# A change to a kernel

A Trainium2 kernel in raw Bass. Each change is traced through the code before it is run; then its result is given, and at the end why.

## The inputs

From the reference program:

~~~python
D_MODEL = 2048
BATCH = 1
SEQ = 256
DEPTH = 1
DEC_BATCH = 8
DEC_SEQ = 16
PAST_LEN = 512
CHUNK = 64
CONV_WIDTH = 4
RMS_EPS = 1e-6
SSM_INNER = D_MODEL
SSM_HEAD_DIM = 64
SSM_HEADS = SSM_INNER // SSM_HEAD_DIM
SSM_GROUPS = 4
SSM_HEADS_PER_GROUP = SSM_HEADS // SSM_GROUPS
SSM_STATE = 128
SSM_CONV_DIM = SSM_INNER + 2 * SSM_GROUPS * SSM_STATE
LRU_WIDTH = D_MODEL
LRU_BLOCKS = 16
LRU_BLOCK_WIDTH = LRU_WIDTH // LRU_BLOCKS
LRU_C = 8.0
N_EXPERT_GROUPS = 4
EXPERTS_PER_GROUP = 8
N_EXPERTS = N_EXPERT_GROUPS * EXPERTS_PER_GROUP
TOP_K = 2
EXPERT_FF = D_MODEL // 4
MOE_BLOCK = 256
PLE_DIM = 256
OFF_Z = SSM_INNER
OFF_XBC = OFF_Z + SSM_CONV_DIM
OFF_DT = OFF_XBC + SSM_HEADS
OFF_GY = OFF_DT + LRU_WIDTH
OFF_XL = OFF_GY + LRU_WIDTH
OFF_GM = OFF_XL + D_MODEL
IN_DIM = OFF_GM + D_MODEL
kernel_name = 'hybrid_ssd_rglru_hiermoe_stream_step'
~~~

The reference program's inputs, by name, type and shape:

~~~text
x_prompt: float32 [1, 256, 2048]
x_sample: float32 [8, 16, 2048]
state_ssm: float32 [1, 8, 32, 64, 128]
state_ssm_conv: float32 [1, 8, 3, 3072]
state_lru: float32 [1, 8, 2048]
state_lru_conv: float32 [1, 8, 3, 2048]
p_prompt: float32 [1, 1, 256, 256]
p_sample: float32 [1, 8, 16, 256]
g_mix: float32 [1, 2048]
w_in: float32 [1, 2048, 13344]
conv_m_w: float32 [1, 4, 3072]
conv_m_b: float32 [1, 3072]
dt_bias: float32 [1, 32]
a_log: float32 [1, 32]
d_skip: float32 [1, 32]
g_ssm: float32 [1, 2048]
w_out_m: float32 [1, 2048, 2048]
conv_r_w: float32 [1, 4, 2048]
conv_r_b: float32 [1, 2048]
w_lru_a: float32 [1, 16, 128, 128]
b_lru_a: float32 [1, 2048]
w_lru_x: float32 [1, 16, 128, 128]
b_lru_x: float32 [1, 2048]
lru_lambda: float32 [1, 2048]
w_out_r: float32 [1, 2048, 2048]
w_o: float32 [1, 2048, 2048]
g_ffn: float32 [1, 2048]
w_router_group: float32 [1, 2048, 4]
b_router_group: float32 [1, 4]
w_router_expert: float32 [1, 2048, 32]
b_router_expert: float32 [1, 32]
w_exp_gate: float32 [1, 32, 2048, 512]
w_exp_up: float32 [1, 32, 2048, 512]
w_exp_down: float32 [1, 32, 512, 2048]
g_ple: float32 [1, 2048]
w_ple_gate: float32 [1, 2048, 2048]
w_ple: float32 [1, 256, 2048]
g_final: float32 [2048]
~~~

## The kernel

This version passes the check below. Parts that the changes do not touch are left out, as marked.

~~~python
import concourse.bass as bass
from concourse import mybir
from contextlib import ExitStack
PARAM_DMAS, CONSTS = 12, 14
SSD_LINKS, LRU_LINKS = 50, 23
D = 2048
KC = D // 128
SEQ, NSEQ, SLEN = 256, 8, 16
T = SEQ + NSEQ * SLEN
NT = T // 128
HEADS, HP, NST, GROUPS = 32, 64, 128, 4
HPG = HEADS // GROUPS
XBC = D + 2 * GROUPS * NST
TAPS = 4
HIST = TAPS - 1
PADDED = HIST + SEQ + NSEQ * (HIST + SLEN)
CONV = PADDED - HIST
S0 = SEQ + HIST
SPAD = SLEN + HIST
OFF_Z, OFF_X = 0, D
OFF_B, OFF_C = OFF_X + D, OFF_X + D + GROUPS * NST
OFF_DT = OFF_X + XBC
OFF_GY = OFF_DT + HEADS
OFF_XL = OFF_GY + D
OFF_GM = OFF_XL + D
OFF_GR = OFF_GM + D
EG, EPG = 4, 8
NE = EG * EPG
FF = D // 4
FC = FF // 128
SLOTS = 64
PASSES = T // SLOTS
PAIRS = NE // 2
PLE = 256
EPS = 1e-6
SLAB = 256
SLABF = KC * SLAB
BIG = 1.0e30
P_GMIX, P_GFFN, P_GPLE, P_GSSM = 0, 16, 32, 48
P_BA, P_BX, P_LAM, P_CB = 64, 80, 96, 112
P_CW = 152
P_CR = P_CW + TAPS * 24
P_ROWS = P_CR + TAPS * 16
NCONV = 40
C_DT, C_CUM, C_DD, C_DDF = 0, 3, 6, 9
def hybrid_stream_step(nc, a, outs, scr):
    fp32, i32, bf16 = mybir.dt.float32, mybir.dt.int32, mybir.dt.bfloat16
    ALU, ACT, AX = mybir.AluOpType, mybir.ActivationFunctionType, mybir.AxisListType
    ds = bass.ds
    (y_p, y_s, ssm_p, sconv_p, lru_p, lconv_p, ssm_s, sconv_s, lru_s, lconv_s) = outs
    acum_d, y_d = scr
    ctx = ExitStack()
    with ctx:
        arena = ctx.enter_context(nc.sbuf_tensor("arena", [128, 53200], fp32))
        banks = [ctx.enter_context(nc.psum_tensor(f"bank{i}", [128, 512], fp32)) for i in range(8)]
        def sem(name):
            return ctx.enter_context(nc.semaphore(name))
        class Region:
            def __init__(self, start, size):
                self.at, self.end = start, start + size
            def take(self, n, parts=128):
                self.at += n
                assert self.at <= self.end, (self.at, self.end)
                return arena[0:parts, self.at - n:self.at]
        def v3(ap, x):
            return ap.rearrange("p (x y) -> p x y", x=x)
        RING, RA, RY, RH, RT = 0, 6 * SLABF, 6 * SLABF + 6144, 6 * SLABF + 2 * 6144, 6 * SLABF + 3 * 6144
        slot = [arena[:, s * SLABF:(s + 1) * SLABF] for s in range(6)]
        slab = [v3(s, KC) for s in slot]
        xnT = v3(arena[:, RA:RA + 6144], KC)
        x_res = v3(arena[:, RA:RA + 6144], NT)
        Y = v3(arena[:, RY:RY + 6144], KC)
        H = v3(arena[:, RH:RH + 6144], KC)
        x_in = v3(arena[:, RH:RH + 6144], NT)
        hist_rows = arena[0:NSEQ * HIST, RY:RY + XBC + D]
        keep = Region(RT, 4040)
        ident = keep.take(128)
        ones = keep.take(128)
        before = keep.take(128)
        causal = v3(keep.take(256), 2)
        stream_of = keep.take(NSEQ)
        pcol = keep.take(384)
# ... lines 83 to 90 left out
        sm = keep.take(256)
# ... lines 92 to 109 left out
        BT, CT = rh.take(T), rh.take(T)
# ... lines 111 to 127 left out
        nrm = [slot[4][:, 0:D], slot[4][:, D:2 * D], arena[:, under.at:under.at + D]]
# ... lines 129 to 140 left out
        n_tr, n_evac = sem("n_tr"), sem("n_evac")
# ... lines 142 to 162 left out
        xn2T = Y
        GATE_AT, UP_AT, DOWN_AT = 2 * SLABF, 4 * SLABF, 0
# ... lines 165 to 168 left out
        L = v3(rr.take(NT * 36), NT)
# ... lines 170 to 183 left out
        pweight = v3(rr.take(2 * NT), 2)
# ... lines 185 to 193 left out
        pT = v3(arena[:, RH:RH + 2 * T], 2)
        p_in = v3(arena[:, RH + 5376:RH + 5376 + NT * PLE], NT)
        assert NT * PLE == 768
        w_ple_sb = v3(slot[2], 2)
        gsig = [arena[:, RH + 2048 + 256 * i:RH + 2304 + 256 * i] for i in range(2)]
        gfin = slot[3][:, 0:D]
        yfin = [slot[3][:, D:2 * D], slot[4][:, 0:D], slot[4][:, D:2 * D]]
        cg = [slot[i][:, h * D:(h + 1) * D] for i in (0, 1, 5) for h in range(2)]
        gffn_in = sem("gffn_in")
        router_in, r_mm, r_lt, r_exp, r_step = sem("router_in"), sem("r_mm"), sem("r_lt"), sem("r_exp"), sem("r_step")
# ... lines 204 to 213 left out
        mch, dn_free, p_loaded, ple_step, f_rc = sem("mch"), sem("dn_free"), sem("p_loaded"), sem("ple_step"), sem("f_rc")
        comb_in, comb_done = [sem(f"comb_in{n}") for n in range(2 * NT)], sem("comb_done")
        ple_in, p_T, p_evac = sem("ple_in"), sem("p_T"), sem("p_evac")
        ple_mm, ple_sig, ple_done = sem("ple_mm"), sem("ple_sig"), sem("ple_done")
        pslab = [sem("pslab0"), sem("pslab1")]
        f_sq, f_ms, f_rt, f_ok = sem("f_sq"), sem("f_ms"), sem("f_rt"), sem("f_ok")
        f_out = [sem(f"f_out{t}") for t in range(NT)]
        gfin_in = sem("gfin_in")
        w_in = a["w_in"]
        def staging(n):
            return nrm[n % 3]
        def cols(w, at):
            return w[0, :, ds(at, SLAB)].rearrange("(k p) c -> p k c", p=128)
        class Chain:
            def __init__(self, eng, s):
                self.eng, self.s, self.base, self.k = eng, s, 0, 0
            def __call__(self, ins):
                self.k += 1
                ins.then_inc(self.s, 1)
                self.eng.wait_ge(self.s, self.base + self.k)
            def loop(self, i, per):
                self.start = self.base + self.k
                self.base, self.k = self.start + i * per, 0
            def end(self, trips, per):
                assert self.k == per, self.k
                self.base, self.k = self.start + trips * per, 0
        def ridx_col(k, t):
            return ridx[:, k * NT + t:k * NT + t + 1]
        def spread(ap, n):
            return ap.unsqueeze(len(ap.shape)).broadcast_to(list(ap.shape) + [n])
        def spread_mid(ap, n):
            return ap.unsqueeze(1).broadcast_to([ap.shape[0], n] + list(ap.shape[1:]))
        def streams(ap):
            return ap[:, SEQ:T].rearrange("p (b t) -> p b t", t=SLEN)
        def pstreams(ap):
            return ap[:, S0:PADDED].rearrange("p (b t) -> p b t", t=SPAD)
# ... lines 250 to 256 left out
        def _(sp):
# ... lines 258 to 262 left out
            def load_slab(parity, w, at, used, count):
                sp.wait_ge(used, count)
                sp.sem_inc(wait_stop, 1)
                sp.dma_start(slab[parity], cols(w, at)).then_inc(slab_loaded[parity], 16)
# ... lines 267 to 308 left out
            def load_part(e, i):
                dst, name = experts[i]
                w = a[name][0, ds(e, 1), :, :]
                if i < 2:
                    w = w.rearrange("o (p k) c -> p (o k) c", p=128)
                else:
                    w = w.rearrange("o (h p c) d -> p (o h) c d", h=2, p=128)
                    dst = dst.rearrange("p (h c) d -> p h c d", h=2)
                sp.dma_start(dst, w).then_inc(ew_loaded[i], 16)
            def load_expert(e, n):
                for i in range(3):
                    sp.wait_ge(e_step, n * 4 + (1, 2, 4)[i])
                    load_part(e, i)
# ... lines 322 to 331 left out
            sp.wait_ge(pass_ready, 1)
            n_pass = sp.value_load(npass_i[0:1, 0:1], min_val=1, max_val=PASSES)
            with sp.Fori(1, n_pass * NE) as n:
                sp.wait_ge(comb_done, (n // NE) * (2 * NT) + 2 * NT + 1)
                sp.sem_inc(wait_stop, 1)
                load_expert(n % NE, n)
            sp.wait_ge(e_step, n_pass * (4 * NE) + 2)
            sp.sem_inc(wait_stop, 1)
            sp.dma_start(w_ple_sb, a["w_ple"][0].rearrange("(k p) c -> p k c", p=128)).then_inc(ple_in, 16)
            sp.dma_start(gfin, a["g_final"].partition_broadcast(128)).then_inc(gfin_in, 16)
            with sp.Fori(0, 4) as i:
                for s in range(2):
                    sp.wait_ge(comb_done, n_pass * (2 * NT) + 2 * s + 3)
                    sp.sem_inc(wait_stop, 1)
                    sp.wait_ge(ple_mm, 6 * i + 3 * s + 1)
                    sp.sem_inc(wait_stop, 1)
                    sp.dma_start(slab[s], cols(a["w_ple_gate"], i * 512 + s * SLAB)).then_inc(pslab[s], 16)
            for t in range(NT):
                sp.wait_ge(f_ok, t + 1)
                dst = y_p[0, t * 128:(t + 1) * 128, :] if t < 2 else y_s.rearrange("b s d -> (b s) d")
                sp.dma_start(dst, yfin[t]).then_inc(f_out[t], 16)
        @block.gpsimd
        def _(pool):
            pool.memset(slot[5][:, 0:384], 0.0).then_inc(consts_ready, 1)
            pool.memset(ident, 0.0).then_inc(consts_ready, 1)
            pool.memset(ones, 1.0).then_inc(consts_ready, 1)
            pool.memset(convmem[:, :, 0:HIST], 0.0).then_inc(consts_ready, 1)
            pool.dma_start(hist_rows[:, 0:XBC], a["state_ssm_conv"][0].rearrange("b k c -> (b k) c")).then_inc(hist_in, 16)
            pool.dma_start(hist_rows[:, XBC:XBC + D], a["state_lru_conv"][0].rearrange("b k c -> (b k) c")).then_inc(hist_in, 16)
            pool.dma_start(sm[:, 0:128], a["state_lru"][0].rearrange("b (c p) -> (b c) p", p=128)).then_inc(hist_in, 16)
            pool.wait_ge(consts_ready, 4)
            pool.affine_select(out=ident, in_=ident, compare_op=ALU.not_equal, fill=1.0, base=0,
# ... lines 364 to 386 left out
            def load_h0(jj, parity):
                pool.dma_start(h0[parity], a["state_ssm"][0].rearrange("b (c h) p n -> (h p) c b n", h=2)[:, ds(jj, 1)].rearrange("q o b n -> q (o b) n")
                               ).then_inc(h0_loaded[parity], 16)
# ... lines 390 to 392 left out
            def store_h(jj, parity):
                pool.wait_ge(hn_done, jj + 2)
                pool.dma_start(ssm_s[0].rearrange("b (c h) p n -> (h p) c b n", h=2)[:, ds(jj, 1)].rearrange("q o b n -> q (o b) n"),
                               h0[parity]).then_inc(hn_stored, 16)
                pool.wait_ge(hn_stored, jj * 16 + 16)
# ... lines 398 to 405 left out
            for t in range(NT):
                src = a["x_prompt"][0, t * 128:(t + 1) * 128, :] if t < 2 else a["x_sample"].rearrange("b s d -> (b s) d")
                pool.dma_start(x_res[:, t, :], src).then_inc(x_again, 16)
            for t in range(NT):
                src = a["p_prompt"][0, 0, t * 128:(t + 1) * 128, :] if t < 2 else a["p_sample"][0].rearrange("b s d -> (b s) d")
# ... lines 411 to 417 left out
            pool.tensor_copy(ones_b, ones).then_inc(bf_ready, 1)
            pool.iota(ie32, pattern=[[1, NE]], base=0, channel_multiplier=0, allow_small_or_imprecise_dtypes=True).then_inc(consts_ready, 1)
            pool.iota(ir32, pattern=[[-1, NE]], base=100, channel_multiplier=0, allow_small_or_imprecise_dtypes=True).then_inc(consts_ready, 1)
            pool.wait_ge(pass_ready, 1)
            n_pass = pool.value_load(npass_i[0:1, 0:1], min_val=1, max_val=PASSES)
            with pool.Fori(0, n_pass) as p:
                for h in range(2):
                    pool.wait_ge(yrow_out[h], p * (16 * NE) + 16 * NE + 1)
                pool.wait_ge(e_step, p * (4 * NE) + 4 * NE + 4)
                for n in range(2 * NT):
                    if n == 0:
                        pool.wait_ge(comb_done, p * (2 * NT) + 2 * NT + 1)
                        pool.sem_inc(wait_stop, 1)
                    pool.indirect_dma_start(out=cg[n], out_offset=None, in_=y_d[:, :],
                                            in_offset=bass.IndirectOffsetOnAxis(ap=ridx_col(n % 2, n // 2), axis=0)).then_inc(comb_in[n], 16)
        @block.scalar
        def _(act):
            A = nc.scalar.activation
# ... lines 436 to 441 left out
            n = 0
            def rows(src, at, count):
                done = 0
                while done < count:
                    r = at + done
                    m = min(count - done, 128 - r % 128)
                    act.dma_start(prow[r % 128:r % 128 + m, r // 128, :], src[done:done + m, :]).then_inc(params_in, 16)
                    done += m
                    nonlocal n
                    n += 1
# ... lines 452 to 454 left out
            def square_tile(n, src, to):
                A(to, src, ACT.Square, accum_out=sm[:, ss_c + n:ss_c + n + 1]).then_inc(n_sq, 1)
                act.wait_ge(n_ms, n + 1)
                A(sm[:, rt_c + n:rt_c + n + 1], sm[:, ms_c + n:ms_c + n + 1], ACT.Sqrt).then_inc(n_rt, 1)
# ... lines 459 to 474 left out
            def to_padded(n, nconv, m):
                act.wait_ge(proj_done, n + 3)
                act.wait_ge(conv_done, nconv + 1)
                bank, r = banks[m % 2], raw[m % 2]
                A(r[:, HIST:S0], bank[:, 0:SEQ], ACT.Copy)
                A(pstreams(r)[:, :, HIST:SPAD], streams(bank[:, 0:T]), ACT.Copy).then_inc(proj_free, 1)
            def history():
                for b in range(2):
                    act.wait_ge(hist_T, b + 1)
                    A(convmem[:, 20 * b:20 * b + 20, HIST:27], v3(banks[6 + b][:, 0:480], 20), ACT.Copy).then_inc(hist_evac, 1)
                act.wait_ge(hist_T, 3)
                A(lru_h0, v3(banks[3][:, 0:128], NSEQ), ACT.Copy).then_inc(hist_evac, 1)
# ... lines 487 to 503 left out
                def silu(m):
                    act.wait_ge(conv_done, 6 * g + m + 3)
                    c = acc[m % 2]
                    A(conv_out[m][:, 0:SEQ], c[:, 0:SEQ], ACT.Silu)
                    A(streams(conv_out[m]), pstreams(c)[:, :, 0:SLEN], ACT.Silu).then_inc(silu_done, 1)
# ... lines 509 to 582 left out
            def x_columns(b):
                act.wait_ge(wo_done, 3 * b + 3)
                for t in range(NT):
                    if b:
                        act.wait_ge(x_sq, 3 * (b - 1) + t + 1)
                    A(xtok[2][:, t * SLAB:(t + 1) * SLAB], x_res[:, t, b * SLAB:(b + 1) * SLAB], ACT.Square,
                      accum_out=ssq[:, t, b:b + 1]).then_inc(x_sq, 1)
                for c in range(2):
                    k = 2 * b + c
                    act.wait_ge(xT_tr, k + 1)
                    A(xn2T[:, k, :], banks[4 + c][:, 0:T], ACT.Identity, scale=pcol[:, P_GFFN + k:P_GFFN + k + 1]).then_inc(xT_evac, 1)
            act.wait_ge(p_T, 1)
            A(pT[:, 0, :], banks[6][:, 0:T], ACT.Copy).then_inc(p_evac, 1)
            A(pT[:, 1, :], banks[3][:, 0:T], ACT.Copy).then_inc(p_evac, 1)
            for b in range(8):
                x_columns(b)
            act.wait_ge(x_ms, 1)
            A(rcol[:, 20, :], rcol[:, 19, :], ACT.Sqrt).then_inc(x_rt, 1)
            act.wait_ge(r_mm, 1)
            A(lgT, banks[7][0:36, 0:T], ACT.Copy).then_inc(lg_out, 1)
            act.wait_ge(x_rstd, 1)
            for t in range(NT):
                act.wait_ge(x_sq, 8 * NT)
                A(v3(xtok[t], KC), x_res[:, t, :].rearrange("p (m k) -> p k m", k=KC), ACT.Identity,
                  scale=rstd3[:, t:t + 1]).then_inc(xtok_ready, 1)
            act.wait_ge(r_lt, 1)
            A(ge, ge, ACT.Exp).then_inc(r_exp, 1)
            act.wait_ge(r_lt, 2)
            A(rcol[:, 8, :], rcol[:, 8, :], ACT.Exp).then_inc(r_exp, 1)
            act.wait_ge(pass_ready, 1)
            n_pass = act.value_load(npass_i[0:1, 0:1], min_val=1, max_val=PASSES)
            with act.Fori(0, n_pass) as p:
                act.wait_ge(comb_done, p * (2 * NT) + 2 * NT + 1)
                with act.Fori(0, PAIRS) as q:
                    for x in range(2):
                        E = p * NE + 2 * q + x
# ... lines 619 to 629 left out
                            act.dma_start(y_d[ds((2 * q + x) * SLOTS, SLOTS), :].rearrange("s (j h c) -> h s j c", j=2, h=2)[h],
                                          yrow[h * SLOTS:(h + 1) * SLOTS, :, :]).then_inc(yrow_out[h], 16)
            for t in range(NT):
                act.wait_ge(comb_done, n_pass * (2 * NT) + 2 * t + 3)
                if t == 2:
                    act.wait_ge(n_tr, 16)
                square_tile(NT + t, x_res[:, t, :], nrm[t % 2])
            with act.Fori(0, 4) as i:
                for n in range(6):
                    act.wait_ge(ple_mm, 6 * i + n + 4)
                    act.wait_ge(ple_done, 6 * i + n + 5)
                    A(gsig[n % 2], banks[n][:, 0:SLAB], ACT.Sigmoid).then_inc(ple_sig, 1)
            act.wait_ge(gfin_in, 16)
            for t in range(NT):
                act.wait_ge(ple_done, 18 + 6 + 4 + t)
                A(yfin[t], x_res[:, t, :], ACT.Square, accum_out=sm[:, t:t + 1]).then_inc(f_sq, 1)
                act.wait_ge(f_ms, t + 1)
                A(sm[:, 8 + t:9 + t], sm[:, 4 + t:5 + t], ACT.Sqrt).then_inc(f_rt, 1)
            for t in range(NT):
                act.wait_ge(f_out[t], 16)
            act.wait_ge(tails_stored, 96)
            act.wait_ge(pst_stored, 16 * GROUPS + 1)
            act.wait_ge(hn_stored, 16 * KC)
        @block.vector
        def _(dve):
            V = nc.vector
            link = Chain(dve, dch)
            TT, TS, STT = V.tensor_tensor, V.tensor_scalar, V.scalar_tensor_tensor
            for started in (y_done, hn_done, l_done, gu_done):
                dve.sem_inc(started, 1)
            dve.sem_inc(comb_done, 2 * NT + 1)
            dve.sem_inc(conv_done, 2)
            dve.sem_inc(n_evac, 4)
            dve.sem_inc(y_free, 1)
            dve.sem_inc(mix_done, 2)
            dve.sem_inc(ple_done, 6)
            V.memset(ss_acc, 0.0)
            def norm_stats(n):
                dve.wait_ge(n_sq, n + 1)
                TS(sm[:, ms_c + n:ms_c + n + 1], sm[:, ss_c + n:ss_c + n + 1], 1.0 / D, EPS, ALU.mult, ALU.add).then_inc(n_ms, 1)
                dve.wait_ge(n_rt, n + 1)
                V.reciprocal(sm[:, rstd_c + n:rstd_c + n + 1], sm[:, rt_c + n:rt_c + n + 1]).then_inc(n_rc, 1)
            def norm_scale(n, src, to):
                dve.wait_ge(n_rc, n + 1)
                TS(to, src, sm[:, rstd_c + n:rstd_c + n + 1], None, ALU.mult).then_inc(n_scaled, 1)
            def norm_evict(n, gain, dst, t):
                for b in range(4):
                    dve.wait_ge(n_tr, 4 * n + b + 1)
                    TT(dst[:, 4 * b:4 * b + 4, t * 128:(t + 1) * 128], v3(banks[b][:, :], 4),
                       spread(pcol[:, gain + 4 * b:gain + 4 * b + 4], 128), ALU.mult).then_inc(n_evac, 1)
            dlink = Chain(dve, dt_link)
            dve.wait_ge(consts_ready, CONSTS)
            dlink(TT(sel, ident[:, 0:32], ident[:, 32:64], ALU.add))
            dlink(TT(sel, sel, ident[:, 64:96], ALU.add))
            TT(sel, sel, ident[:, 96:128], ALU.add).then_inc(dt_sel, 1)
            dve.wait_ge(ptr_done, 1)
            dlink(V.tensor_copy(pcol[:, 0:16], banks[6][:, 0:16]))
# ... lines 687 to 869 left out
            R = lambda c: rcol[:, c, :]
# ... lines 871 to 894 left out
            def first_of(oh, vals, top, cand):
                link(TT(oh, vals, spread(top, NE), ALU.is_equal))
                link(TT(oh, oh, spread_mid(ir32, NT), ALU.mult))
                link(V.tensor_reduce(cand, oh, AX.X, ALU.max))
                link(TT(oh, oh, spread(cand, NE), ALU.is_equal))
# ... lines 900 to 905 left out
            def next_pick(q):
                for t in range(NT):
                    last = TT(pick[:, t, :].rearrange("p (e s) -> p e s", s=SLOTS),
                              spread(rankm[:, t, ds(q * 2, 2)] if not isinstance(q, int) else rankm[:, t, 2 * q:2 * q + 2], SLOTS),
                              spread_mid(iota64, 2), ALU.is_equal)
                last.then_inc(pick_ready, 1)
            def xe_columns(n, b):
                dve.wait_ge(xe_tr, n * 4 + b + 2)
                TT(xe[:, 4 * b:4 * b + 4, :], v3(banks[4 + b % 2][:, :], 4),
                   spread(gffn_p[:, 4 * b:4 * b + 4], 128), ALU.mult).then_inc(xe_evac, 1)
# ... lines 916 to 949 left out
            with dve.Fori(0, n_pass) as p:
# ... lines 951 to 960 left out
                def expert_pair(q):
                    next_pick((q + 1) % PAIRS)
                    for x in range(2):
                        E = p * NE + 2 * q + x
                        dve.wait_ge(e_step, 4 * E + 4 + 2)
                        dve.wait_ge(gu_act, E + 2)
                        TT(v3(hrow[x], 2), v3(hrow[x], 2), banks[2 * x + 1][:, 0:FF // 2].rearrange("p (m c) -> p c m", c=2),
                           ALU.mult).then_inc(h_mul, 1)
                        if x == 1:
                            for b in range(4):
                                xe_columns(p * PAIRS + q + 1, b)
                        dve.wait_ge(h_tr, E + 1)
                        dve.wait_ge(e_step, 4 * E + 4)
                        V.tensor_copy(hid[x], v3(banks[2 * x + 1][:, FF // 2:FF], FC)).then_inc(gu_done, 1)
                dve.sem_inc(wait_stop, 1)
                with dve.Fori(0, PAIRS - 1) as q:
                    expert_pair(q)
                dve.wait_ge(pick_ready, p * PAIRS + PAIRS)
                dve.sem_inc(wait_stop, 1)
                mlink(TS(rankm, rankm, float(SLOTS), None, ALU.subtract))
                dve.sem_inc(wait_stop, 1)
                expert_pair(PAIRS - 1)
                for n in range(2 * NT):
                    k, t = n % 2, n // 2
                    dve.wait_ge(comb_in[n], p * 16 + 16)
                    STT(x_res[:, t, :], cg[n], pweight[:, k, t:t + 1], x_res[:, t, :], ALU.mult, ALU.add).then_inc(comb_done, 1)
                    dve.wait_ge(comb_done, p * (2 * NT) + 2 * NT + n + 2)
                mlink.end(1, 13)
            for t in range(NT):
                norm_stats(NT + t)
                norm_scale(NT + t, x_res[:, t, :], nrm[t % 2])
                norm_evict(NT + t, P_GPLE, xn2T, t)
            with dve.Fori(0, 4) as i:
                for n in range(6):
                    dve.wait_ge(ple_sig, 6 * i + n + 1)
                    xr = x_res[:, n % 3, ds(i * 512 + (n // 3) * SLAB, SLAB)]
                    TT(gsig[n % 2], gsig[n % 2], banks[n][:, SLAB:2 * SLAB], ALU.mult).then_inc(ple_step, 1)
                    dve.wait_ge(ple_step, 6 * i + n + 1)
                    TT(xr, xr, gsig[n % 2], ALU.add).then_inc(ple_done, 1)
            for t in range(NT):
                dve.wait_ge(f_sq, t + 1)
                TS(sm[:, 4 + t:5 + t], sm[:, t:t + 1], 1.0 / D, EPS, ALU.mult, ALU.add).then_inc(f_ms, 1)
                dve.wait_ge(f_rt, t + 1)
                V.reciprocal(sm[:, 12 + t:13 + t], sm[:, 8 + t:9 + t]).then_inc(f_rc, 1)
                dve.wait_ge(f_rc, t + 1)
                STT(yfin[t], x_res[:, t, :], sm[:, 12 + t:13 + t], gfin, ALU.mult, ALU.mult).then_inc(f_ok, 1)
        @block.tensor
        def _(pe):
            mm, tr = nc.tensor.matmul, nc.tensor.transpose
            pe.sem_inc(proj_done, 2)
            for started in (y_mm, l_mm, xe_tr):
                pe.sem_inc(started, 1)
            pe.sem_inc(mix_mm, 2)
            pe.sem_inc(wo_mm, 3)
            pe.sem_inc(ple_mm, 3)
            pe.sem_inc(e_step, 4)
            pe.wait_ge(consts_ready, CONSTS)
            pe.wait_ge(gmix_in, 16)
            tr(banks[6][:, 0:16], prow[0:16, 0, :], ident[0:16, 0:16]).then_inc(ptr_done, 1)
            def norm_T(n, src):
                pe.wait_ge(n_scaled, n + 1)
                for b in range(4):
                    pe.wait_ge(n_evac, 4 * n + b + 1)
                    for q in range(4):
                        last = tr(banks[b][:, 128 * q:128 * q + 128], src[:, (4 * b + q) * 128:(4 * b + q + 1) * 128], ident)
                    last.then_inc(n_tr, 1)
            for t in range(NT):
                norm_T(t, staging(t))
            def history_and_params():
                pe.wait_ge(hist_in, 16 * 3)
                for b in range(2):
                    for c in range(20):
                        last = tr(banks[6 + b][:, 24 * c:24 * c + 24], hist_rows[:, (20 * b + c) * 128:(20 * b + c + 1) * 128], ident[0:24, 0:24])
                    last.then_inc(hist_T, 1)
                tr(banks[3][:, 0:128], sm[:, 0:128], ident).then_inc(hist_T, 1)
                pe.wait_ge(params_in, 16 * PARAM_DMAS)
                for b in range(3):
                    last = tr(banks[2][:, 128 * b:128 * b + 128], prow[:, b, :], ident)
                last.then_inc(ptr_done, 1)
            def dt_partial():
                pe.wait_ge(dt_loaded, 16)
                for k in range(KC // 4):
                    for j in range(4):
                        last = mm(banks[4][32 * j:32 * j + HEADS, 0:T], w_dt[:, 4 * k + j, :], xnT[:, 4 * k + j, :],
                                  start=(k == 0), stop=(k == KC // 4 - 1))
                last.then_inc(dt_part, 1)
            def dt_sum():
                pe.wait_ge(dt_sel, 2)
                mm(banks[5][0:HEADS, 0:T], sel, dt4, start=True, stop=True).then_inc(dt_done, 1)
            def dt_columns():
                pe.wait_ge(dt_step, 5)
                for n, (src, t) in enumerate([(dtT, 0), (dtT, 1), (dtT, 2), (cumT, 0), (cumT, 1), (cumT, 2),
                                              (ddT, 0), (ddT, 1), (ddT, 2), (ddfT, 0)]):
                    last = tr(banks[5][:, 32 * n:32 * n + 32], src[:, t * 128:(t + 1) * 128], ident[0:32, 0:32])
                last.then_inc(dt_tr, 1)
            def ssd_group(g):
                opening = {0: history_and_params, 1: dt_partial, 2: dt_sum, 4: dt_columns} if isinstance(g, int) else {}
                def group_slab(m, w):
                    for c in range(2):
                        pe.wait_ge(proj_free, 10 * g + m + c + 1)
                        for k in range(KC):
                            last = mm(banks[(m + c) % 2][:, 0:T], w[:, k, c * 128:(c + 1) * 128], xnT[:, k, :],
                                      start=(k == 0), stop=(k == KC - 1))
                        last.then_inc(proj_done, 1)
                        if m + c in opening:
                            opening[m + c]()
# ... lines 1067 to 1175 left out
            def x_transposes(b):
                pe.wait_ge(wo_done, 3 * b + 3)
                for c in range(2):
                    k = 2 * b + c
                    if k >= 2:
                        pe.wait_ge(xT_evac, k - 1)
                    for t in range(NT):
                        last = tr(banks[4 + c][:, t * 128:(t + 1) * 128], x_res[:, t, k * 128:(k + 1) * 128], ident)
                    last.then_inc(xT_tr, 1)
            def logits(b):
                for k in (2 * b, 2 * b + 1):
                    pe.wait_ge(xT_evac, k + 1)
                    last = mm(banks[7][0:36, 0:T], w_r[:, k, :], xn2T[:, k, :], start=(k == 0), stop=(k == KC - 1))
                return last
# ... lines 1190 to 1226 left out
            def pick_tokens(n):
                pe.wait_ge(pick_ready, n + 1)
                for b in range(4):
                    pe.wait_ge(xe_evac, n * 4 + b + 1)
                    for q4 in range(4):
                        for t in range(NT):
                            last = mm(banks[4 + b % 2][:, q4 * 128:(q4 + 1) * 128], xtok[t][:, (4 * b + q4) * 128:(4 * b + q4 + 1) * 128],
                                      pick[:, t, :], start=(t == 0), stop=(t == NT - 1))
                    last.then_inc(xe_tr, 1)
# ... lines 1236 to 1239 left out
            with pe.Fori(0, n_pass) as p:
                with pe.Fori(0, PAIRS) as q:
                    for x in range(2):
                        E = p * NE + 2 * q + x
                        pe.wait_ge(xe_evac, (p * PAIRS + q) * 4 + 4 + 2)
                        pe.wait_ge(gu_done, E + 1)
                        for i, w in enumerate((v3(arena[:, GATE_AT:GATE_AT + 2 * SLABF], KC), v3(arena[:, UP_AT:UP_AT + 2 * SLABF], KC))):
# ... lines 1247 to 1249 left out
                                    last = mm(banks[2 * x + i][h * SLOTS:(h + 1) * SLOTS, 0:FF // 2], xe[:, k, x * SLOTS:(x + 1) * SLOTS],
                                              w[:, k, h * (FF // 2):(h + 1) * (FF // 2)], start=(k == 0), stop=(k == KC - 1))
                            last.then_inc(e_step, 1)
                        if x == 1:
                            pick_tokens(p * PAIRS + q + 1)
                        pe.wait_ge(h_mul, E + 1)
                        for c in range(2):
                            last = tr(banks[2 * x + 1][:, FF // 2 + c * 128:FF // 2 + (c + 1) * 128], hrow[x][:, c * 128:(c + 1) * 128], ident)
# ... lines 1258 to 1266 left out
                                    last = mm(banks[6 + j][h * SLOTS:(h + 1) * SLOTS, :], hid[x][:, n, :],
                                              wd[:, f, (2 * j + h) * 512:(2 * j + h + 1) * 512], start=(n == 0), stop=(n == FC - 1))
                            last.then_inc(e_step, 1)
            for t in range(NT):
                norm_T(NT + t, nrm[t % 2])
            pe.wait_ge(n_evac, 24 + 4)
            pe.wait_ge(ple_in, 16)
            with pe.Fori(0, 4) as i:
                for s in range(2):
                    pe.wait_ge(pslab[s], 16 * i + 16)
                    for t in range(NT):
                        pe.wait_ge(ple_done, 6 * i + 3 * s + t + 1)
                        bank = banks[3 * s + t]
                        for k in range(KC):
                            mm(bank[:, 0:SLAB], xn2T[:, k, t * 128:(t + 1) * 128], slab[s][:, k, :], start=(k == 0), stop=(k == KC - 1))
                        for k in range(2):
                            last = mm(bank[:, SLAB:2 * SLAB], pT[:, k, t * 128:(t + 1) * 128], w_ple_sb[:, k, ds(i * 512 + s * SLAB, SLAB)],
                                      start=(k == 0), stop=(k == 1))
                        last.then_inc(ple_mm, 1)
_INS = ['x_prompt', 'x_sample', 'state_ssm', 'state_ssm_conv', 'state_lru', 'state_lru_conv', 'p_prompt', 'p_sample',
        'g_mix', 'w_in', 'conv_m_w', 'conv_m_b', 'dt_bias', 'a_log', 'd_skip', 'g_ssm', 'w_out_m',
        'conv_r_w', 'conv_r_b', 'w_lru_a', 'b_lru_a', 'w_lru_x', 'b_lru_x', 'lru_lambda', 'w_out_r', 'w_o',
        'g_ffn', 'w_router_group', 'b_router_group', 'w_router_expert', 'b_router_expert',
        'w_exp_gate', 'w_exp_up', 'w_exp_down', 'g_ple', 'w_ple_gate', 'w_ple', 'g_final']
_OUTS = [(1, SEQ, D), (NSEQ, SLEN, D),
         (1, 1, HEADS, HP, NST), (1, 1, HIST, XBC), (1, 1, D), (1, 1, HIST, D),
         (1, NSEQ, HEADS, HP, NST), (1, NSEQ, HIST, XBC), (1, NSEQ, D), (1, NSEQ, HIST, D)]
def kernel(**inputs):
# ... lines 1295 to 1301 left out
    for name in _INS:
        x = _np.ascontiguousarray(inputs[name])
        arrays[f"in_{name}_dram"] = x
        ins[name] = nc.dram_tensor(f"in_{name}_dram", x.shape, _mybir.dt.from_np(x.dtype), kind="ExternalInput").ap()
    outs = [nc.dram_tensor(f"out_{i}_dram", s, f32, kind="ExternalOutput").ap() for i, s in enumerate(_OUTS)]
    scratch = [nc.dram_tensor(n, s, f32).ap() for n, s in
# ... lines 1308 to 1312 left out
~~~

## The check

Each version is built for the chip and then run in the instruction-level simulator with its race detector on. The run must end, and the outputs must be finite and agree with the reference within bounds. A version can fail by a data race, a semaphore race, a deadlock, NaN or inf, wrong values, a read of memory that it has not written, or a refusal by the build. The simulator fills memory that was never written with NaN and refuses most reads of bytes that still belong to an earlier tile. The race detector takes semaphore waits and drains, with what follows from them, as order. Queue order serves between TensorE's matmuls and transposes, except in the row-tile case below; on another engine it does not order a compute instruction's write after an earlier compute instruction's read, whatever the distance. It also counts as data races, when nothing orders them, two engines on one PSUM bank and 32-partition quadrant, reads included; two matmuls from different row tiles of one tiling mode into one bank and quadrant; and two Pool instructions in which different Q7 cores both read or both write the same 16 partitions, the cores being counted from each operand's start partition. A wait on an engine's compute instruction covers its earlier compute instructions. Most reads of SBUF or PSUM bytes last written under another tensor's name are refused, padding included.

## Change 1, to the kernel above

~~~diff
--- before.py
+++ after.py
@@ -31,6 +31,7 @@
 SLOTS = 64
 PASSES = T // SLOTS
 PAIRS = NE // 2
+COMB = 3 * NT
 PLE = 256
 EPS = 1e-6
 SLAB = 256
@@ -195,9 +196,16 @@
         p_in = v3(arena[:, RH + 5376:RH + 5376 + NT * PLE], NT)
         assert NT * PLE == 768
         w_ple_sb = v3(slot[2], 2)
-        gsig = [arena[:, RH + 2048 + 256 * i:RH + 2304 + 256 * i] for i in range(2)]
-        gfin = slot[3][:, 0:D]
-        yfin = [slot[3][:, D:2 * D], slot[4][:, 0:D], slot[4][:, D:2 * D]]
+        gsig = [arena[:, RH + 5376 + 256 * i:RH + 5632 + 256 * i] for i in range(2)]
+        xsq = arena[:, RH + 2 * T:RH + 2 * T + D]
+        gfin = slot[5][:, 0:D]
+        yfin = [arena[:, keep.at + t * D:keep.at + (t + 1) * D] for t in range(NT)]
+        ple_slab = [[slab[3], slab[4]], [slab[0], slab[1]]]
+        units = [(i, t, h) for i in range(4) for t in range(NT) for h in range(2)]
+        YCUT = 1280
+        q_ss, q_ms, q_rt, q_rstd = (sm[:, 4 * i:4 * i + NT] for i in range(4))
+        f_ss = v3(sm[:, 16:16 + 8 * NT], NT)
+        f_sum, f_mean, f_root, f_rstd = (sm[:, 40 + 4 * i:40 + 4 * i + NT] for i in range(4))
         cg = [slot[i][:, h * D:(h + 1) * D] for i in (0, 1, 5) for h in range(2)]
         gffn_in = sem("gffn_in")
         router_in, r_mm, r_lt, r_exp, r_step = sem("router_in"), sem("r_mm"), sem("r_lt"), sem("r_exp"), sem("r_step")
@@ -215,9 +223,11 @@
         comb_in, comb_done = [sem(f"comb_in{n}") for n in range(2 * NT)], sem("comb_done")
         ple_in, p_T, p_evac = sem("ple_in"), sem("p_T"), sem("p_evac")
         ple_mm, ple_sig, ple_done = sem("ple_mm"), sem("ple_sig"), sem("ple_done")
-        pslab = [sem("pslab0"), sem("pslab1")]
-        f_sq, f_ms, f_rt, f_ok = sem("f_sq"), sem("f_ms"), sem("f_rt"), sem("f_ok")
-        f_out = [sem(f"f_out{t}") for t in range(NT)]
+        pslab = [sem(f"pslab{n}") for n in range(4)]
+        xp_tr, xp_evac, q_sq, q_mean, q_root, q_ok = (sem("xp_tr"), sem("xp_evac"), sem("q_sq"), sem("q_mean"), sem("q_root"),
+                                                      sem("q_ok"))
+        f_sq, f_ms, f_rt, f_ok, f_chain = sem("f_sq"), sem("f_ms"), sem("f_rt"), sem("f_ok"), sem("f_chain")
+        y_scaled, f_out = sem("y_scaled"), sem("f_out")
         gfin_in = sem("gfin_in")
         w_in = a["w_in"]
         def staging(n):
@@ -332,24 +342,31 @@
             sp.wait_ge(pass_ready, 1)
             n_pass = sp.value_load(npass_i[0:1, 0:1], min_val=1, max_val=PASSES)
             with sp.Fori(1, n_pass * NE) as n:
-                sp.wait_ge(comb_done, (n // NE) * (2 * NT) + 2 * NT + 1)
+                sp.wait_ge(comb_done, (n // NE) * COMB + COMB + 1)
                 sp.sem_inc(wait_stop, 1)
                 load_expert(n % NE, n)
             sp.wait_ge(e_step, n_pass * (4 * NE) + 2)
             sp.sem_inc(wait_stop, 1)
+            def load_ple(i, h):
+                sp.dma_start(ple_slab[i % 2][h], cols(a["w_ple_gate"], i * 512 + h * SLAB)).then_inc(pslab[2 * (i % 2) + h], 16)
+            load_ple(0, 0)
             sp.dma_start(w_ple_sb, a["w_ple"][0].rearrange("(k p) c -> p k c", p=128)).then_inc(ple_in, 16)
+            load_ple(0, 1)
+            for h in range(2):
+                sp.wait_ge(comb_done, n_pass * COMB + 1 + 3 * (h + 1))
+                sp.sem_inc(wait_stop, 1)
+                load_ple(1, h)
+            sp.wait_ge(comb_done, n_pass * COMB + 1 + COMB)
+            sp.sem_inc(wait_stop, 1)
             sp.dma_start(gfin, a["g_final"].partition_broadcast(128)).then_inc(gfin_in, 16)
-            with sp.Fori(0, 4) as i:
-                for s in range(2):
-                    sp.wait_ge(comb_done, n_pass * (2 * NT) + 2 * s + 3)
-                    sp.sem_inc(wait_stop, 1)
-                    sp.wait_ge(ple_mm, 6 * i + 3 * s + 1)
-                    sp.sem_inc(wait_stop, 1)
-                    sp.dma_start(slab[s], cols(a["w_ple_gate"], i * 512 + s * SLAB)).then_inc(pslab[s], 16)
+            for i in range(2, 4):
+                for h in range(2):
+                    sp.wait_ge(ple_mm, 6 * (i - 2) + 5 + h)
+                    load_ple(i, h)
             for t in range(NT):
                 sp.wait_ge(f_ok, t + 1)
                 dst = y_p[0, t * 128:(t + 1) * 128, :] if t < 2 else y_s.rearrange("b s d -> (b s) d")
-                sp.dma_start(dst, yfin[t]).then_inc(f_out[t], 16)
+                sp.dma_start(dst[:, 0:YCUT], yfin[t][:, 0:YCUT]).then_inc(f_out, 16)
         @block.gpsimd
         def _(pool):
             pool.memset(slot[5][:, 0:384], 0.0).then_inc(consts_ready, 1)
@@ -426,7 +443,7 @@
                 pool.wait_ge(e_step, p * (4 * NE) + 4 * NE + 4)
                 for n in range(2 * NT):
                     if n == 0:
-                        pool.wait_ge(comb_done, p * (2 * NT) + 2 * NT + 1)
+                        pool.wait_ge(comb_done, p * COMB + COMB + 1)
                         pool.sem_inc(wait_stop, 1)
                     pool.indirect_dma_start(out=cg[n], out_offset=None, in_=y_d[:, :],
                                             in_offset=bass.IndirectOffsetOnAxis(ap=ridx_col(n % 2, n // 2), axis=0)).then_inc(comb_in[n], 16)
@@ -612,7 +629,7 @@
             act.wait_ge(pass_ready, 1)
             n_pass = act.value_load(npass_i[0:1, 0:1], min_val=1, max_val=PASSES)
             with act.Fori(0, n_pass) as p:
-                act.wait_ge(comb_done, p * (2 * NT) + 2 * NT + 1)
+                act.wait_ge(comb_done, p * COMB + COMB + 1)
                 with act.Fori(0, PAIRS) as q:
                     for x in range(2):
                         E = p * NE + 2 * q + x
@@ -630,23 +647,37 @@
                             act.dma_start(y_d[ds((2 * q + x) * SLOTS, SLOTS), :].rearrange("s (j h c) -> h s j c", j=2, h=2)[h],
                                           yrow[h * SLOTS:(h + 1) * SLOTS, :, :]).then_inc(yrow_out[h], 16)
             for t in range(NT):
-                act.wait_ge(comb_done, n_pass * (2 * NT) + 2 * t + 3)
-                if t == 2:
-                    act.wait_ge(n_tr, 16)
-                square_tile(NT + t, x_res[:, t, :], nrm[t % 2])
-            with act.Fori(0, 4) as i:
-                for n in range(6):
-                    act.wait_ge(ple_mm, 6 * i + n + 4)
-                    act.wait_ge(ple_done, 6 * i + n + 5)
-                    A(gsig[n % 2], banks[n][:, 0:SLAB], ACT.Sigmoid).then_inc(ple_sig, 1)
-            act.wait_ge(gfin_in, 16)
-            for t in range(NT):
-                act.wait_ge(ple_done, 18 + 6 + 4 + t)
-                A(yfin[t], x_res[:, t, :], ACT.Square, accum_out=sm[:, t:t + 1]).then_inc(f_sq, 1)
-                act.wait_ge(f_ms, t + 1)
-                A(sm[:, 8 + t:9 + t], sm[:, 4 + t:5 + t], ACT.Sqrt).then_inc(f_rt, 1)
-            for t in range(NT):
-                act.wait_ge(f_out[t], 16)
+                for b in range(4):
+                    act.wait_ge(xp_tr, 4 * t + b + 1)
+                    for q in range(4):
+                        k = 4 * b + q
+                        last = A(xn2T[:, k, t * 128:(t + 1) * 128], banks[b][:, q * 128:(q + 1) * 128], ACT.Identity,
+                                 scale=pcol[:, P_GPLE + k:P_GPLE + k + 1])
+                    last.then_inc(xp_evac, 1)
+                if t:
+                    act.wait_ge(q_sq, t)
+                A(xsq, x_res[:, t, :], ACT.Square, accum_out=q_ss[:, t:t + 1]).then_inc(q_sq, 1)
+            act.wait_ge(q_mean, 1)
+            A(q_rt, q_ms, ACT.Sqrt).then_inc(q_root, 1)
+            act.wait_ge(q_ok, 1)
+            act.wait_ge(q_sq, NT)
+            for u, (i, t, h) in enumerate(units):
+                act.wait_ge(ple_mm, u + 1)
+                A(gsig[u % 2], banks[4 + u % 4][:, 0:SLAB], ACT.Sigmoid, scale=q_rstd[:, t:t + 1]).then_inc(ple_sig, 1)
+                act.wait_ge(ple_done, u + 1)
+                if u:
+                    act.wait_ge(f_sq, u)
+                at = i * 512 + h * SLAB
+                A(xsq[:, 0:SLAB], x_res[:, t, at:at + SLAB], ACT.Square, accum_out=f_ss[:, t, 2 * i + h:2 * i + h + 1]).then_inc(f_sq, 1)
+                if (i, h) == (3, 1):
+                    act.wait_ge(f_ms, t + 1)
+                    A(f_root[:, t:t + 1], f_mean[:, t:t + 1], ACT.Sqrt).then_inc(f_rt, 1)
+                    act.wait_ge(f_rc, t + 1)
+                    A(yfin[t][:, YCUT:D], yfin[t][:, YCUT:D], ACT.Identity, scale=f_rstd[:, t:t + 1]).then_inc(y_scaled, 1)
+                    act.wait_ge(y_scaled, t + 1)
+                    dst = y_p[0, t * 128:(t + 1) * 128, :] if t < 2 else y_s.rearrange("b s d -> (b s) d")
+                    act.dma_start(dst[:, YCUT:D], yfin[t][:, YCUT:D]).then_inc(f_out, 16)
+            act.wait_ge(f_out, 32 * NT)
             act.wait_ge(tails_stored, 96)
             act.wait_ge(pst_stored, 16 * GROUPS + 1)
             act.wait_ge(hn_stored, 16 * KC)
@@ -657,12 +688,11 @@
             TT, TS, STT = V.tensor_tensor, V.tensor_scalar, V.scalar_tensor_tensor
             for started in (y_done, hn_done, l_done, gu_done):
                 dve.sem_inc(started, 1)
-            dve.sem_inc(comb_done, 2 * NT + 1)
+            dve.sem_inc(comb_done, COMB + 1)
             dve.sem_inc(conv_done, 2)
             dve.sem_inc(n_evac, 4)
             dve.sem_inc(y_free, 1)
             dve.sem_inc(mix_done, 2)
-            dve.sem_inc(ple_done, 6)
             V.memset(ss_acc, 0.0)
             def norm_stats(n):
                 dve.wait_ge(n_sq, n + 1)
@@ -966,12 +996,11 @@
                         dve.wait_ge(gu_act, E + 2)
                         TT(v3(hrow[x], 2), v3(hrow[x], 2), banks[2 * x + 1][:, 0:FF // 2].rearrange("p (m c) -> p c m", c=2),
                            ALU.mult).then_inc(h_mul, 1)
-                        if x == 1:
-                            for b in range(4):
-                                xe_columns(p * PAIRS + q + 1, b)
                         dve.wait_ge(h_tr, E + 1)
                         dve.wait_ge(e_step, 4 * E + 4)
                         V.tensor_copy(hid[x], v3(banks[2 * x + 1][:, FF // 2:FF], FC)).then_inc(gu_done, 1)
+                    for b in range(4):
+                        xe_columns(p * PAIRS + q + 1, b)
                 dve.sem_inc(wait_stop, 1)
                 with dve.Fori(0, PAIRS - 1) as q:
                     expert_pair(q)
@@ -983,27 +1012,38 @@
                 for n in range(2 * NT):
                     k, t = n % 2, n // 2
                     dve.wait_ge(comb_in[n], p * 16 + 16)
-                    STT(x_res[:, t, :], cg[n], pweight[:, k, t:t + 1], x_res[:, t, :], ALU.mult, ALU.add).then_inc(comb_done, 1)
-                    dve.wait_ge(comb_done, p * (2 * NT) + 2 * NT + n + 2)
+                    for lo, hi in ((0, D),) if k == 0 else ((0, D // 2), (D // 2, D)):
+                        STT(x_res[:, t, lo:hi], cg[n][:, lo:hi], pweight[:, k, t:t + 1], x_res[:, t, lo:hi],
+                            ALU.mult, ALU.add).then_inc(comb_done, 1)
+                    dve.wait_ge(comb_done, p * COMB + COMB + 1 + 3 * t + (3 if k else 1))
                 mlink.end(1, 13)
-            for t in range(NT):
-                norm_stats(NT + t)
-                norm_scale(NT + t, x_res[:, t, :], nrm[t % 2])
-                norm_evict(NT + t, P_GPLE, xn2T, t)
-            with dve.Fori(0, 4) as i:
-                for n in range(6):
-                    dve.wait_ge(ple_sig, 6 * i + n + 1)
-                    xr = x_res[:, n % 3, ds(i * 512 + (n // 3) * SLAB, SLAB)]
-                    TT(gsig[n % 2], gsig[n % 2], banks[n][:, SLAB:2 * SLAB], ALU.mult).then_inc(ple_step, 1)
-                    dve.wait_ge(ple_step, 6 * i + n + 1)
-                    TT(xr, xr, gsig[n % 2], ALU.add).then_inc(ple_done, 1)
-            for t in range(NT):
-                dve.wait_ge(f_sq, t + 1)
-                TS(sm[:, 4 + t:5 + t], sm[:, t:t + 1], 1.0 / D, EPS, ALU.mult, ALU.add).then_inc(f_ms, 1)
-                dve.wait_ge(f_rt, t + 1)
-                V.reciprocal(sm[:, 12 + t:13 + t], sm[:, 8 + t:9 + t]).then_inc(f_rc, 1)
-                dve.wait_ge(f_rc, t + 1)
-                STT(yfin[t], x_res[:, t, :], sm[:, 12 + t:13 + t], gfin, ALU.mult, ALU.mult).then_inc(f_ok, 1)
+            dve.wait_ge(q_sq, NT)
+            TS(q_ms, q_ss, 1.0 / D, EPS, ALU.mult, ALU.add).then_inc(q_mean, 1)
+            dve.wait_ge(q_root, 1)
+            V.reciprocal(q_rstd, q_rt).then_inc(q_ok, 1)
+            flink = Chain(dve, f_chain)
+            for u, (i, t, h) in enumerate(units):
+                if (i, t, h) == (3, 0, 0):
+                    dve.wait_ge(gfin_in, 16)
+                if (i, h) == (3, 0):
+                    TT(yfin[t][:, 0:3 * 512], x_res[:, t, 0:3 * 512], gfin[:, 0:3 * 512], ALU.mult)
+                dve.wait_ge(ple_sig, u + 1)
+                at = i * 512 + h * SLAB
+                xr = x_res[:, t, at:at + SLAB]
+                TT(gsig[u % 2], gsig[u % 2], banks[4 + u % 4][:, SLAB:2 * SLAB], ALU.mult).then_inc(ple_step, 1)
+                dve.wait_ge(ple_step, u + 1)
+                TT(xr, xr, gsig[u % 2], ALU.add).then_inc(ple_done, 1)
+                if i == 3:
+                    dve.wait_ge(ple_done, u + 1)
+                    flink(TT(yfin[t][:, at:at + SLAB], xr, gfin[:, at:at + SLAB], ALU.mult))
+                if (i, h) == (3, 1):
+                    dve.wait_ge(f_sq, u + 1)
+                    flink(V.tensor_reduce(f_sum[:, t:t + 1], f_ss[:, t, :], AX.X, ALU.add))
+                    TS(f_mean[:, t:t + 1], f_sum[:, t:t + 1], 1.0 / D, EPS, ALU.mult, ALU.add).then_inc(f_ms, 1)
+                    dve.wait_ge(f_rt, t + 1)
+                    V.reciprocal(f_rstd[:, t:t + 1], f_root[:, t:t + 1]).then_inc(f_rc, 1)
+                    dve.wait_ge(f_rc, t + 1)
+                    TS(yfin[t][:, 0:YCUT], yfin[t][:, 0:YCUT], f_rstd[:, t:t + 1], None, ALU.mult).then_inc(f_ok, 1)
         @block.tensor
         def _(pe):
             mm, tr = nc.tensor.matmul, nc.tensor.transpose
@@ -1012,7 +1052,6 @@
                 pe.sem_inc(started, 1)
             pe.sem_inc(mix_mm, 2)
             pe.sem_inc(wo_mm, 3)
-            pe.sem_inc(ple_mm, 3)
             pe.sem_inc(e_step, 4)
             pe.wait_ge(consts_ready, CONSTS)
             pe.wait_ge(gmix_in, 16)
@@ -1250,8 +1289,6 @@
                                     last = mm(banks[2 * x + i][h * SLOTS:(h + 1) * SLOTS, 0:FF // 2], xe[:, k, x * SLOTS:(x + 1) * SLOTS],
                                               w[:, k, h * (FF // 2):(h + 1) * (FF // 2)], start=(k == 0), stop=(k == KC - 1))
                             last.then_inc(e_step, 1)
-                        if x == 1:
-                            pick_tokens(p * PAIRS + q + 1)
                         pe.wait_ge(h_mul, E + 1)
                         for c in range(2):
                             last = tr(banks[2 * x + 1][:, FF // 2 + c * 128:FF // 2 + (c + 1) * 128], hrow[x][:, c * 128:(c + 1) * 128], ident)
@@ -1267,22 +1304,35 @@
                                     last = mm(banks[6 + j][h * SLOTS:(h + 1) * SLOTS, :], hid[x][:, n, :],
                                               wd[:, f, (2 * j + h) * 512:(2 * j + h + 1) * 512], start=(n == 0), stop=(n == FC - 1))
                             last.then_inc(e_step, 1)
-            for t in range(NT):
-                norm_T(NT + t, nrm[t % 2])
-            pe.wait_ge(n_evac, 24 + 4)
-            pe.wait_ge(ple_in, 16)
-            with pe.Fori(0, 4) as i:
-                for s in range(2):
-                    pe.wait_ge(pslab[s], 16 * i + 16)
-                    for t in range(NT):
-                        pe.wait_ge(ple_done, 6 * i + 3 * s + t + 1)
-                        bank = banks[3 * s + t]
-                        for k in range(KC):
-                            mm(bank[:, 0:SLAB], xn2T[:, k, t * 128:(t + 1) * 128], slab[s][:, k, :], start=(k == 0), stop=(k == KC - 1))
-                        for k in range(2):
-                            last = mm(bank[:, SLAB:2 * SLAB], pT[:, k, t * 128:(t + 1) * 128], w_ple_sb[:, k, ds(i * 512 + s * SLAB, SLAB)],
-                                      start=(k == 0), stop=(k == 1))
-                        last.then_inc(ple_mm, 1)
+                    pick_tokens(p * PAIRS + q + 1)
+            def tile_transposes(t):
+                for half in range(2):
+                    pe.wait_ge(comb_done, n_pass * COMB + 3 * t + 3 + half)
+                    pe.sem_inc(wait_stop, 1)
+                    for b in (2 * half, 2 * half + 1):
+                        if t:
+                            pe.wait_ge(xp_evac, 4 * (t - 1) + b + 1)
+                        for q in range(4):
+                            k = 4 * b + q
+                            last = tr(banks[b][:, q * 128:(q + 1) * 128], x_res[:, t, k * 128:(k + 1) * 128], ident)
+                        last.then_inc(xp_tr, 1)
+            tile_transposes(0)
+            for u, (i, t, h) in enumerate(units):
+                bank, w = banks[4 + u % 4], ple_slab[i % 2][h]
+                pe.wait_ge(pslab[2 * (i % 2) + h], 16 * (i // 2) + 16)
+                pe.wait_ge(xp_evac, 4 * t + 4)
+                if u >= 4:
+                    pe.wait_ge(ple_done, u - 3)
+                for k in range(KC):
+                    mm(bank[:, 0:SLAB], xn2T[:, k, t * 128:(t + 1) * 128], w[:, k, :], start=(k == 0), stop=(k == KC - 1))
+                if u == 0:
+                    pe.wait_ge(ple_in, 16)
+                for k in range(2):
+                    last = mm(bank[:, SLAB:2 * SLAB], pT[:, k, t * 128:(t + 1) * 128], w_ple_sb[:, k, i * 512 + h * SLAB:i * 512 + (h + 1) * SLAB],
+                              start=(k == 0), stop=(k == 1))
+                last.then_inc(ple_mm, 1)
+                if u < 2:
+                    tile_transposes(u + 1)
 _INS = ['x_prompt', 'x_sample', 'state_ssm', 'state_ssm_conv', 'state_lru', 'state_lru_conv', 'p_prompt', 'p_sample',
         'g_mix', 'w_in', 'conv_m_w', 'conv_m_b', 'dt_bias', 'a_log', 'd_skip', 'g_ssm', 'w_out_m',
         'conv_r_w', 'conv_r_b', 'w_lru_a', 'b_lru_a', 'w_lru_x', 'b_lru_x', 'lru_lambda', 'w_out_r', 'w_o',
~~~

### Trace

1. Hunks in order.
 - COMB = 9 is added.
 - Buffers: gsig moves to RH+5376, xsq is new at RH+768, gfin goes to slot 5, yfin goes to keep.at, ple_slab uses slots 3/4 and 0/1, and the small columns sit in sm[0:55].
 - Semaphores: four pslab, xp_*, q_*, f_chain, y_scaled, one f_out.
 - SP: comb_done counts and the PLE loads. Pool and ACT: comb_done counts.
 - ACT: tail rewritten (evacuation, squares, sigmoid, final scale, half of the store).
 - DVE: initial increments, xe_columns after both experts, the k=1 combine in halves, tail rewritten.
 - PE: ple_mm start removed, pick_tokens moved, transposes and 24 unrolled units.

2. comb_done counts. The start is 10, and each pass adds 3 tiles × (1+2) = 9. Before pass p the value is 9p+10, which is what SP `(n // NE) * COMB + COMB + 1`, Pool and ACT ask for. DVE's own wait for p=0, t=0 is 11 after k=0 and 13 after k=1. For t=2, k=1 it is 19. Each equals the value just produced, so the k=1 STT sees the finished k=0 sum.

3. Consumers in the last pass, writing N = n_pass. The pass starts at 9N+1. PE waits for `3 * t + 3 + half`. For t=0, half 0, 9N+3 means k=0 and the first half of k=1 have landed. Half 0 transposes k=0..7, columns 0..1023, and the STT cut is D//2 = 1024. Half 1 waits for 9N+4. For t=2 the values are 9N+9 and 9N+10, and the last is the final value. The halves match.

4. Could the moved pick_tokens deadlock or overwrite xe?
 - PE now finishes expert x=1, then runs pick_tokens(n). DVE finishes x=1 with gu_done, then calls xe_columns. PE's waits on h_mul and gu_done are met before DVE reaches xe_tr, so no cycle forms.
 - xe is overwritten only after DVE's `e_step, 4 * E + 4 + 2` for x=1, which means both gate and up reads are complete.
 - The next pair waits for xe_evac q*4+6, written by those copies.
 - pick is rewritten by next_pick after DVE waited for xe_tr up to 4n+5, the fourth bank. Banks 4 and 5 are used by no down projection, which takes 6 and 7.

5. Slot reuse by the loads. SP waits for e_step 128N+2, the last expert's gate and up, so slots 2 to 5 are read out. Slots 3/4 and w_ple in slot 2 then load safely. Slot 0 holds cg[0], cg[1]. Its load waits for 9N+4, so tile 0 is combined, and Pool's gather had already waited for all down matmuls (4NE+4 per pass). Slot 1 waits for 9N+7. gfin over cg[4] waits for 9N+10. For i=2 the waits are ple_mm 5 and 6, and the last users of slots 3 and 4 are u=4 and u=5. For i=3 they are 11 and 12, for u=10 and 11. Each pslab reaches 16 then 32, with the second load issued after the first was consumed.

6. PSUM on entry to the tail. Banks 0–3 were last read by ACT (gu_act) and DVE (hid copies); DVE passed both before the combine that PE awaits. Banks 4 and 5 were read by xe_columns, earlier on DVE than the combine. Banks 6 and 7 were evacuated before yrow_out, which Pool awaits before the gathers. Tile t reuses bank b after xp_evac 4(t-1)+b+1. Unit u uses bank 4+u%4 and for u≥4 waits for ple_done u-3, so unit u-4 is finished by ACT and DVE both. The second group's start clears bits but not data, and the first group has closed, so the Trainium skill's PSUM page makes the shared bank harmless.

7. PE/ACT/DVE cycle? PE runs tiles 0, u=0, tile 1, u=1, tile 2, u=2, u=3, then u=4 waits for ple_done 1. DVE gives it after q_ok, which needs three squares, hence only tile 2's transposes. Those precede u=2 on PE, and ACT evacuates all three tiles before any sigmoid. It advances.

8. Sums and x_res. ACT squares tile t after xp_tr 4t+4, which PE issued after both combine halves. DVE rewrites x_res only after q_sq 3, with ple_sig implying the unit's xp_evac and so the transpose reads. The gain is applied per chunk at evacuation, and rstd is applied as the sigmoid scale per token partition, so the projection is algebraically the same. gsig[u%2] is rewritten by ACT after ple_done u in the previous iteration, so u-2 is consumed. xsq rewrites wait for q_sq or f_sq.

9. Final scale. `TT(yfin[t][:, 0:3 * 512], ...)` carries no increment. Are its inputs settled, and is its result ordered? At t=0 (u=18), x_res unit u=13 is covered by later ple_step waits; at t=2 (u=22), u=17 likewise. Before the TS, DVE waits for f_rc from a later instruction of its own, and ACT's f_rc wait covers it too. f_ss has 8 columns per tile, 2i+h from 0 to 7, all written by f_sq u+1. DVE scales 0:1280 and ACT scales 1280:2048, disjoint. ACT waits for y_scaled before its DMA. f_out totals 6 × 16 = 96 = 32*NT, the only wait.

10. Addresses. keep ends at 43008+4040 = 47048; plus 6144 is 53192, at most 53200. xsq covers RH+768..2816 and gsig RH+5376..5888 of the dead p_in, whose PE reads preceded p_evac. pT stays at RH..768. The placement of rr, pweight, xe and xtok is left out. If pweight lay in RH+768..2816, ACT's first square would race with the combine of tile 1. That question cannot be settled from the printed lines; xe is D columns wide, which would fit there and would be dead by then. yfin is first written at u=18, after every expert read.

11. Legality. ACT takes AP scales from SBUF; each DVE product has one PSUM input at most; no Pool instruction touches PSUM. The net gain is about eight semaphores, and the total is not printed.

12. Nothing printed fails. The riskiest new access is xsq over RH+768, beside the reads of pweight still running. For the printed neighbours, the closing lines are the comb_done waits in tile_transposes followed by xp_tr. The forecast is a pass, with the hidden layout as the remaining doubt.

Verdict before the run: it passes the check (chance of passing: 80 in 100).

### Result

The version passed the check.

## Why change 1 passed

A near version failed with a semaphore race:

~~~text
SemaphoreRace: PE (I-5849) waits for semaphore $227 pslab0 >= 16, which can be met by SP (I-345) (incremented it to 16) and also by SP (I-354) (incremented it to 32): on hardware the wait may pass after either.
~~~

From that version to this one:

~~~diff
--- before.py
+++ after.py
@@ -224,5 +224,5 @@
         ple_in, p_T, p_evac = sem("ple_in"), sem("p_T"), sem("p_evac")
         ple_mm, ple_sig, ple_done = sem("ple_mm"), sem("ple_sig"), sem("ple_done")
-        pslab = [sem("pslab0"), sem("pslab1")]
+        pslab = [sem(f"pslab{n}") for n in range(4)]
         xp_tr, xp_evac, q_sq, q_mean, q_root, q_ok = (sem("xp_tr"), sem("xp_evac"), sem("q_sq"), sem("q_mean"), sem("q_root"),
                                                       sem("q_ok"))
@@ -349,5 +349,5 @@
             sp.sem_inc(wait_stop, 1)
             def load_ple(i, h):
-                sp.dma_start(ple_slab[i % 2][h], cols(a["w_ple_gate"], i * 512 + h * SLAB)).then_inc(pslab[h], 16)
+                sp.dma_start(ple_slab[i % 2][h], cols(a["w_ple_gate"], i * 512 + h * SLAB)).then_inc(pslab[2 * (i % 2) + h], 16)
             load_ple(0, 0)
             sp.dma_start(w_ple_sb, a["w_ple"][0].rearrange("(k p) c -> p k c", p=128)).then_inc(ple_in, 16)
@@ -1320,5 +1320,5 @@
             for u, (i, t, h) in enumerate(units):
                 bank, w = banks[4 + u % 4], ple_slab[i % 2][h]
-                pe.wait_ge(pslab[h], 16 * i + 16)
+                pe.wait_ge(pslab[2 * (i % 2) + h], 16 * (i // 2) + 16)
                 pe.wait_ge(xp_evac, 4 * t + 4)
                 if u >= 4:
~~~

The easiest place to break was the early prefetch. `load_ple(1, h)` is issued once `comb_done` reaches 9N+4 or 9N+7 (N = `n_pass`), with no wait for PE to use `load_ple(0, h)`. PE's first unit can still be waiting for the first slab then.

In the near version both loads increment `pslab[h]`, and PE waits for `16 * i + 16`. The message says `pslab0 >= 16` can be met by I-345 or I-354; by their counts, 16 and 32, these are `load_ple(0, 0)` and `load_ple(1, 0)`.

The passing version uses `pslab[2 * (i % 2) + h]` and waits for `16 * (i // 2) + 16`. Each semaphore then carries only loads i and i+2. Load 2 follows `ple_mm` 5 or 6, the last units of i=0 for h=0 and h=1; load 3 follows 11 or 12. PE has therefore passed the wait for 16 before the increment to 32 is issued.

The original kernel was protected by `sp.wait_ge(ple_mm, 6 * i + 3 * s + 1)` before each reload.

The deciding rule, that a wait must not be meetable by an increment ordered neither after the wait nor after the increments it counts, lies behind the message. The Trainium skill's DMA page supports it: two DMAs in flight on one semaphore can fill a count early. On a chip the near version could read an unfinished slab (not run).

The trace in hindsight. The forecast was right. Step 5 decided it: "Each pslab reaches 16 then 32, with the second load issued after the first was consumed". The recount agrees: `ple_mm` 5, 6, 11 and 12 belong to u=4, 5, 10 and 11.

Step 12 limits "the closing lines are the comb_done waits in tile_transposes followed by xp_tr" to the printed neighbours; those lines do not order `xsq` against the `pweight` reads that it names just before. For t=0 those waits reach only 9N+3 and 9N+4, while the combines of tiles 1 and 2 read `pweight` up to 9N+10. Only the unprinted placement can separate the bytes.

Step 10 left that open and guessed at `xe`; step 6's evacuation of banks 6 and 7 also rested partly on left-out lines. The pass settles both for the simulator.

To carry over. When a change prefetches a second DMA load before the first is consumed, and the consumer waits for the first alone rather than for the total of both, check that the two do not share a semaphore unless the second is issued after the first has completed, and that any later load on the same semaphore that this wait does not count is issued only after the consumer has passed its wait for the earlier one or after the earlier one has completed.
